# A change to a kernel

A Trainium2 kernel in raw Bass. Each change is traced through the code before it is run; then its result is given, and at the end why.

## The inputs

From the reference program:

~~~python
D_MODEL = 1024
BATCH = 1
SEQ = 256
DEPTH = 2
POOL_WINDOWS = (2, 4, 8, 16)
POOL_WIDTH = 512
POOL_GROUP = POOL_WIDTH // len(POOL_WINDOWS)
N_HEADS = 8
HEAD_DIM = 64
ATTN_WIDTH = N_HEADS * HEAD_DIM
MOBA_BLOCK = 256
MOBA_TOP_K = 3
Q_CHUNK = 64
ROPE_THETA = 10000.0
N_BRANCH = 2
IN_WIDTH = POOL_WIDTH + 3 * ATTN_WIDTH + N_BRANCH * D_MODEL
D_FF = 2816
EPS = 1e-6
NEG = -1e30
GRID_W = 64
NA_HEADS = 8
NA_HEAD_DIM = 64
NA_WIN_ROWS = 8
NA_WIN_COLS = 16
NA_W = NA_HEADS * NA_HEAD_DIM
RET_HEADS = 4
RET_QK_DIM = 128
RET_V_DIM = 256
RET_CHUNK = 128
RET_QK_W = RET_HEADS * RET_QK_DIM
RET_V_W = RET_HEADS * RET_V_DIM
ROPE_BASE = 10000.0
IN_SIZES = (NA_W, NA_W, NA_W, RET_QK_W, RET_QK_W, RET_V_W, RET_V_W, D_MODEL, D_MODEL)
IN_SPLITS = tuple(int(s) for s in np.cumsum(IN_SIZES)[:-1])
D_IN = int(sum(IN_SIZES))
CONV_W = 3
PLE_DIM = 256
LN_EPS = 1e-5
GN_EPS = 1e-6
DEEPNORM_ALPHA = (2.0 * DEPTH) ** 0.25
DEEPNORM_BETA = (8.0 * DEPTH) ** -0.25
def setup_inputs(seed=0):
    out = dict(first_inputs(seed))
    for name, value in second_inputs(seed + 1).items():
        if name != "x":
            out[name + "_2"] = value
    return out
def setup_inputs(seed=0):
    import zlib
    import numpy as np
    out = dict(_drawn_inputs(seed))
    spreads = {}
    factors = {'q_norm': 4.513,
     'k_norm': 4.336,
     'na_rpb_2': 59.161,
     'ret_decay_f_2': 24.512,
     'ret_decay_b_2': 24.624,
     'w_branch_a_2': 2.713,
     'conv_b_2': 8.0}
    for name, (base, spread) in spreads.items():
        noise = np.random.default_rng([zlib.crc32(name.encode()), seed]).standard_normal(out[name].shape)
        drawn = base * np.exp(spread * noise) if base else spread * noise
        out[name] = __import__('jax').numpy.asarray(drawn.astype(out[name].dtype))
    for name, factor in factors.items():
        out[name] = (out[name] * factor).astype(out[name].dtype)
    return out
~~~

## The kernel

This version passes the check below. Parts that the changes do not touch are left out, as marked.

~~~python
from contextlib import ExitStack
import numpy as np
import concourse.bass as bass
from concourse import mybir
F32 = mybir.dt.float32
F32R = mybir.dt.float32r
ACT = mybir.ActivationFunctionType
ALU = mybir.AluOpType
AX_X = mybir.AxisListType.X
P = 128
T = 256
D = 1024
DT = D // P
TT = T // P
DEPTH = 2
D_FF = 2816
PAIRS = D_FF // T
HEADS, HEAD_DIM = 8, 64
HALVES = HEADS // 2
WINDOWS = (2, 4, 8, 16)
POOL_EDGE = max(WINDOWS)
RET_HEADS, RET_QK, RET_V = 4, 128, 256
GRID_W, NA_ROWS, NA_COLS = 64, 8, 16
# ... lines 24 to 37 left out
MIX2 = 42
# ... lines 39 to 42 left out
C_FFN1, C_MIX, C_FFN2, C_GATE, C_SCALE, C_Q, C_K = 0, 8, 16, 24, 40, 44, 45
COLS1 = 46
FT = 2 * D_FF // P
# ... lines 46 to 58 left out
    def __init__(self, sem, hybrid, second=0, setup=0, between=0):
        self.sem = sem
        self.per = (hybrid, second)
        self.before = (setup, setup + DEPTH * hybrid + between)
# ... lines 63 to 65 left out
    def at(self, signal, n):
        return self.layer * signal.per[self.kind] + (signal.before[self.kind] + n)
# ... lines 68 to 78 left out
def hybrid_and_neighbourhood_kernel(nc, xT, stream, cols1, cols2, pool_w, pT, rpb, consts, out):
    ctx = ExitStack()
    with ctx:
# ... lines 82 to 85 left out
        def signal(name, hybrid, second=0, setup=0, between=0):
            return Signal(sem(name), hybrid, second, setup, between)
# ... lines 88 to 91 left out
        in_hi = sb("in_hi", [P, DT, T], F32R)
        in_lo = sb("in_lo", [P, DT, T], F32R)
        att_hi = sb("att_hi", [P, HALVES, T], F32R)
        att_lo = sb("att_lo", [P, HALVES, T], F32R)
        br_hi = sb("br_hi", [P, DT, T], F32R)
        br_lo = sb("br_lo", [P, DT, T], F32R)
# ... lines 98 to 104 left out
        cur = sb("cur", [P, COLS2])
# ... lines 106 to 117 left out
        group = sb("group", [P, 2, TT, 12])
        soft = sb("soft", [P, 2, TT, T])
# ... lines 120 to 123 left out
        area2 = sb("area2", [P, DT, T])
        area3 = sb("area3", [P, DT, T])
        area4 = sb("area4", [P, HEADS * ROW_STEPS * GRID_W])
        area5 = sb("area5", [P, DT, T])
        work = area0
# ... lines 129 to 137 stand in the diff
        u = area4[:, 0:4 * T].rearrange("p (g t) -> p g t", g=4)
        sums = [area4[:, (1 + b) * 4 * T:(2 + b) * 4 * T].rearrange("p (g t) -> p g t", g=4) for b in (0, 1)]
        pool_both = area5[:, 0:4, :].rearrange("p a t -> p (a t)")
        pool_cur = area5[:, 4:6, :].rearrange("p a t -> p (a t)")
        qk_sq = area3[:, 0:4, :].rearrange("p (b a) t -> p b (a t)", b=2)
        silu_g = area4[:, 0:DT * T].rearrange("p (f t) -> p f t", f=DT)
        ret_qk = area2
        ret_v = area3[:, :, :].rearrange("p f t -> p (f t)").rearrange("p (a n) -> p a n", a=TT)
        ret_turn = ret_v[:, :, 3 * T:4 * T]
# ... lines 147 to 152 stand in the diff
        def flat(ap):
            return ap.rearrange("p a t -> p (a t)")
        ident = konst[:, K_IDENT:K_IDENT + P]
        mean_of = konst[:, K_MEAN:K_MEAN + P]
# ... lines 157 to 174 left out
        out_done = sem("out_done")
# ... lines 176 to 180 left out
        xg_ready = signal("xg_ready", 3 * DT, setup=DT)
# ... lines 182 to 194 left out
        gate_taps = signal("gate_taps", 0, PAIRS)
# ... lines 196 to 198 left out
        up_taps = signal("up_taps", 0, PAIRS)
# ... lines 200 to 203 left out
        mix_evac = signal("mix_evac", 16, 32)
        branch_evac = signal("branch_evac", 2, 6)
# ... lines 206 to 219 left out
        pool_in = sem("pool_in")
# ... lines 221 to 227 stand in the diff
        merged_hi = signal("merged_hi", 4, 4)
# ... lines 229 to 240 left out
        xs_hi = signal("xs_hi", 0, 2 * DT, between=DT)
        xs_ready = signal("xs_ready", 0, 2 * DT, between=DT)
# ... lines 243 to 253 left out
        ret_var = signal("ret_var", 0, RET_HEADS)
        ret_rstd = signal("ret_rstd", 0, RET_HEADS)
        ret_o = signal("ret_o", 0, RET_HEADS)
        ret_turned = signal("ret_turned", 0, RET_HEADS)
        ret_y = signal("ret_y", 0, RET_HEADS)
        ret_hi = signal("ret_hi", 0, RET_HEADS)
        ret_ready = signal("ret_ready", 0, RET_HEADS)
        ple_split_hi = signal("ple_split_hi", 0, 1)
        ple_split = signal("ple_split", 0, 1)
# ... lines 263 to 268 stand in the diff
        var_ready = signal("var_ready", 0, 2)
# ... lines 270 to 273 left out
        x_new = signal("x_new", 0, 2 * DT)
        block = ctx.enter_context(nc.Block())
        @block.sync
        def _(sp):
            sp.dma_start(col1[:, :, :].rearrange("p l c -> p (l c)"), cols1).then_inc(col1_in, 16)
            for j in range(HALVES):
                sp.dma_start(flat(x[:, 2 * j:2 * j + 2, :]), xT[:, j * 2 * T:(j + 1) * 2 * T]).then_inc(x_in[j], 16)
            for s in range(SLOTS):
                sp.dma_start(raw[:, s, :], stream[s]).then_inc(raw_full[s], 16)
                if s == 0:
                    sp.dma_start(konst[:, 0:K_COS1], consts[:, 0:K_COS1]).then_inc(matrices_in, 16)
            sp.dma_start(konst[:, K_COS1:CONSTS], consts[:, K_COS1:CONSTS]).then_inc(konst_in, 16)
            sp.dma_start(col2[:, :, :].rearrange("p l c -> p (l c)"), cols2).then_inc(col2_in, 16)
            with sp.Fori(1, STREAM // SLOTS) as n:
                for s in range(SLOTS):
# ... lines 289 to 297 stand in the diff
            pool.memset(eps5, LN_EPS).then_inc(small_set, 1)
# ... lines 299 to 305 left out
            def power(out, base):
                return pool.tensor_tensor(out, base, minus_half.unsqueeze(1).broadcast_to([P, *base.shape[1:]])
                                          if len(base.shape) > 2 else minus_half.broadcast_to([P, TT]), ALU.pow)
            def rest(out, whole, upper):
                return pool.tensor_tensor(out, whole, upper.bitcast(F32), ALU.subtract)
            def norm(here, n):
                pool.wait_ge(ms_ready.sem, here.at(ms_ready, n + 1))
                power(rs[:, :], ms[:, :]).then_inc(rs_ready.sem, 1)
                for k in range(DT):
                    pool.wait_ge(xn_hi.sem, here.at(xn_hi, DT * n + k + 1))
                    rest(in_lo[:, k, :], work_of[n][:, k, :], in_hi[:, k, :]).then_inc(xn_ready.sem, 1)
            def merged_lower(here, merged, upper, lower):
                for j in range(HALVES):
                    pool.wait_ge(merged_hi.sem, here.at(merged_hi, j + 1))
# ... lines 320 to 325 stand in the diff
                    pool.wait_ge(xs_hi.sem, here.at(xs_hi, DT * n + k + 1))
                    rest(br_lo[:, k, :], x[:, k, :], br_hi[:, k, :]).then_inc(xs_ready.sem, 1)
            def sum_squares(here, n):
                first = work_of[n][:, 0:2, :]
                for j in range(1, HALVES):
# ... lines 331 to 333 left out
                    pool.tensor_tensor(first, first, work_of[n][:, 2 * j:2 * j + 2, :], ALU.add).then_inc(sq_sum.sem, 1)
# ... lines 335 to 378 left out
            pool.wait_ge(pool_y.sem, DEPTH)
            load_tables(0, 1)
            with pool.Fori(0, DEPTH) as layer:
                here = Place(1, layer)
                pool.wait_ge(xs_ready.sem, here.at(xs_ready, 0))
                pool.wait_ge(cur_ready.sem, here.at(cur_ready, 1))
                for h in range(RET_HEADS):
                    pool.tensor_tensor(decays[:, h, :], later, cur[:, C_LF + h:C_LF + h + 1].broadcast_to([P, TT * T]),
                                       ALU.mult).then_inc(dist_step.sem, 1)
                    pool.tensor_tensor(backward[:, h, :], earlier, cur[:, C_LB + h:C_LB + h + 1].broadcast_to([P, TT * T]),
                                       ALU.mult).then_inc(dist_step.sem, 1)
                pool.wait_ge(dist_step.sem, here.at(dist_step, 2 * RET_HEADS))
# ... lines 391 to 399 stand in the diff
                pool.wait_ge(ret_y.sem, here.at(ret_y, RET_HEADS))
                pool.wait_ge(ple_split.sem, here.at(ple_split, 1))
                layer_norm(here, 0)
                with pool.If(layer < DEPTH - 1):
                    load_tables(nc.s_assert_within(layer + 1, 1, DEPTH - 1, skip_runtime_bounds_check_because="the If bounds it"),
# ... lines 405 to 407 left out
        def _(act):
            def split_hi(s, uses):
                act.wait_ge(raw_full[s], (uses + 1) * 16)
                act.activation(w_hi[:, s, :], raw[:, s, :], ACT.Copy).then_inc(hi_ready[s], 1)
            def chunk_done(here, c, turn=0):
                act.wait_ge(w_used[c % SLOTS], here.uses(c, turn) + 1)
            def split_after(here, c, turn=0):
                split_hi(c % SLOTS, here.uses(c, turn) + 1)
# ... lines 416 to 436 left out
            def ffn(here, c0, f):
                final = c0 + FFN_CHUNKS - 1
                def step(kind, i, c, turn):
                    if c != final:
                        chunk_done(here, c, turn)
                    if c == c0:
                        norm_mean(here, 2 * f)
                        act.activation(glu_a, banks[4][:, :, :], ACT.Copy).then_inc(gate_out.sem, 1)
                        split_after(here, c, turn)
                        act.wait_ge(gate_scaled.sem, here.at(gate_scaled, 2 * f + 1))
                        act.activation(glu_a, glu_a, ACT.Silu).then_inc(gate_act.sem, 1)
                        norm_upper(here, 2 * f)
                        return
                    if kind == "A":
                        act.activation(glu_a, banks[4][:, :, :], ACT.Silu).then_inc(gate_act.sem, 1)
                    if c == c0 + 1:
                        hidden_upper(here, f * PAIRS)
                    if c == final - 2:
                        hidden_upper(here, f * PAIRS + PAIRS - 1, att_hi)
                    if kind == "D" and c < final - 1:
                        hidden_upper(here, i + (f * PAIRS + 1))
                    if c != final:
                        split_after(here, c, turn)
                ffn_walk(act, c0, step)
            def softmax_exp(here, h, keys, scale):
                act.wait_ge(nmax_ready.sem, here.at(nmax_ready, h + 1))
                b = h % 2
                for a in range(TT):
                    part = soft[:, b, a, 0:keys[a]]
# ... lines 466 to 475 left out
            def attention_out(here, j):
                act.wait_ge(pv_done.sem, here.at(pv_done, 2 * j + 2))
                act.activation(att_hi[:, j, :], banks[7][:, j % 2, :], ACT.Copy).then_inc(att_hi_ready.sem, 1)
# ... lines 479 to 486 left out
            with act.Fori(0, DEPTH) as layer:
                here = Place(0, layer)
                split_hi(2, here.uses(2))
# ... lines 490 to 501 stand in the diff
                    bank = banks[4 + m % 2]
                    if m == 0:
                        norm_mean(here, 1)
                    if m < 4:
                        col = C_Q if m < 2 else C_K
                        act.activation(qk[:, 2 * m:2 * m + 2, :], bank[:, :, :], ACT.Copy, scale=cur[:, col:col + 1]
                                       ).then_inc(mix_evac.sem, 1)
                        if m >= 2:
                            act.wait_ge(qk_ms.sem, here.at(qk_ms, m - 1))
                        act.activation(qk_sq[:, m % 2, :], flat(bank[:, :, :]), ACT.Square).then_inc(qk_sq_ready.sem, 1)
                    elif m < 6:
                        act.activation(v_tok[:, :, (m - 4) * T:(m - 3) * T], bank[:, :, :], ACT.Copy
# ... lines 514 to 521 stand in the diff
                    if 1 <= m < 5:
                        p = m - 1
                        act.wait_ge(qk_ms.sem, here.at(qk_ms, m))
                        for a in range(TT):
                            at = a * 2 * HEADS + 4 * p
                            e = act.activation(qk_var[:, a, 4 * p:4 * p + 4], banks[0][:, 0, at:at + 4], ACT.Identity,
                                               bias=floor[:, a:a + 1] if p < 2 else eps6, scale=float(HEAD_DIM) if p < 2 else 1.0)
                        e.then_inc(qk_var_ready.sem, 1)
                    if m == 10:
                        act.wait_ge(pool_y.sem, here.at(pool_y, 1))
                        for g in range(4):
                            act.activation(br_hi[:, g, :], banks[g // 2][:, g % 2, :], ACT.Copy,
                                           scale=cur[:, C_SCALE + g:C_SCALE + g + 1]).then_inc(pool_hi.sem, 1)
                    if 0 <= m - 8 < HEADS:
                        weights_out(here, m - 8, CAUSAL_KEYS)
                    if m >= 10 and m % 2 == 0 and (m - 10) // 2 < HALVES:
# ... lines 538 to 547 stand in the diff
                    if m >= 20:
# ... lines 549 to 557 stand in the diff
                        if m == 4:
                            act.wait_ge(k_spread.sem, here.at(k_spread, 1))
                        act.activation(k_cols[:, :, :].rearrange("p a (h d) -> p a h d", d=HEAD_DIM),
                                       qk_rs[:, :, 4 * p:4 * p + 4].unsqueeze(3).broadcast_to([P, TT, 4, HEAD_DIM]), ACT.Copy
# ... lines 562 to 573 left out
            with act.Fori(0, DEPTH) as layer:
# ... lines 575 to 577 left out
                def layer_norm(n, col_b, spare=lambda: None):
# ... lines 579 to 581 left out
                    for k in range(DT):
# ... lines 583 to 585 left out
                        act.activation(br_hi[:, k, :], work[:, k, :], ACT.Identity,
                                       bias=cur[:, col_b + k:col_b + k + 1]).then_inc(xs_hi.sem, 1)
# ... lines 588 to 591 left out
                for m in range(MIX2):
                    chunk_done(here, m)
                    bank = banks[4 + m % 2]
# ... lines 595 to 618 left out
                    elif m >= 38:
# ... lines 620 to 622 left out
                        act.activation(ple_gate[:, j % 2, :], flat(bank[:, :, :]), ACT.Sigmoid).then_inc(mix_evac.sem, 1)
# ... lines 624 to 630 left out
                        attention_out(here, (m - 8) // 2)
                    if 0 <= m - 5 < HEADS:
# ... lines 633 to 638 stand in the diff
                        act.wait_ge(ple_in_sem, (layer + 1) * 16)
                        act.activation(ple_hi[:, :, :], ple_in[:, :, :], ACT.Copy).then_inc(ple_split_hi.sem, 1)
                    if 28 <= m < 31:
                        split_after(here, m)
                        merged_upper(here, merged2, br_hi, m - 28)
                    elif m == 31:
                        merged_upper(here, merged2, br_hi, m - 28)
# ... lines 646 to 649 left out
                    elif m == 36:
                        def ple_first():
                            for a in range(2):
                                e = act.activation(ple_out[:, 2 * a:2 * a + 2, :], banks[4 + a][:, :, :], ACT.Copy)
                            e.then_inc(mix_evac.sem, 1)
                            split_after(here, m)
                        layer_norm(0, C_B1, ple_first)
                    elif m == 37:
                        for a in range(2):
# ... lines 659 to 665 stand in the diff
                    if c < CHUNKS[1] - 2:
                        chunk_done(here, c, turn)
                    if kind == "A":
                        for a in range(2):
                            mid = cur[:, bass.ds(i * 2 + (C_TAP + FT + a), 1)]
                            add = cur[:, bass.ds(i * 2 + (C_CONVB + a), 1)]
                            e = act.activation(glu_a[:, a, :], banks[4][:, a, :], ACT.Identity, bias=add, scale=mid)
                        e.then_inc(gate_act.sem, 1)
                    if kind == "B":
                        for a in range(2):
                            mid = cur[:, bass.ds(i * 2 + (C_TAP + FT + FT // 2 + a), 1)]
                            add = cur[:, bass.ds(i * 2 + (C_CONVB + FT // 2 + a), 1)]
# ... lines 678 to 698 left out
        def _(dve):
# ... lines 700 to 705 left out
            def split_after(here, c, turn=0):
                split_lo(c % SLOTS, here.uses(c, turn) + 1)
            def rest(out, whole, upper):
                return dve.tensor_tensor(out, whole, upper.bitcast(F32), ALU.subtract)
# ... lines 710 to 724 left out
            def ffn(here, c0, f, gains, n_next, next_gains):
                final = c0 + FFN_CHUNKS - 1
                def step(kind, i, c, turn):
                    if c != final:
                        chunk_done(here, c, turn)
                    if c == c0:
                        factor = rstd_norm.unsqueeze(1).broadcast_to([P, 2, T])
                        norm_factor(here, 2 * f)
                        dve.wait_ge(gate_out.sem, here.at(gate_out, f + 1))
                        dve.tensor_tensor(glu_a, glu_a, factor, ALU.mult).then_inc(gate_scaled.sem, 1)
                        norm(here, 2 * f, gains)
                        dve.wait_ge(gate_act.sem, here.at(gate_act, f * PAIRS + 1))
                        dve.tensor_tensor(glu_a, glu_a, factor, ALU.mult).then_inc(gate_scaled.sem, 1)
                        split_after(here, c, turn)
                        return
                    if kind == "B":
                        if c == c0 + 1:
                            dve.wait_ge(gate_scaled.sem, here.at(gate_scaled, 2 * f + 2))
                        else:
                            dve.wait_ge(gate_act.sem, here.at(gate_act, i + (f * PAIRS + 1)))
                            dve.wait_ge(hid_ready.sem, here.at(hid_ready, i + f * PAIRS))
                        dve.tensor_tensor(hidden, glu_a, banks[5][:, :, :], ALU.mult).then_inc(prod_ready.sem, 1)
                    if c == c0 + 1:
                        hidden_lower(here, f * PAIRS)
                    if c == final - 2:
                        hidden_lower(here, f * PAIRS + PAIRS - 1, att_hi, att_lo)
                    if kind == "D" and c < final - 1:
                        hidden_lower(here, i + (f * PAIRS + 1))
                    if c < final - 1:
                        split_after(here, c, turn)
                    elif c == final:
                        for j in range(HALVES):
                            if j < HALVES - 1:
                                dve.wait_ge(acc_done.sem, here.at(acc_done, f * (HALVES - 1) + j + 1))
                            else:
                                chunk_done(here, c)
                            two = x[:, 2 * j:2 * j + 2, :]
                            dve.scalar_tensor_tensor(out=two, in0=banks[j][:, :, :], scalar=0.5, in1=two, op0=ALU.mult,
                                                     op1=ALU.add).then_inc(x_ready.sem, 1)
                            if j >= 1:
                                xg_lower(here, n_next, next_gains, [j - 1])
                        xg_lower(here, n_next, next_gains, [HALVES - 1])
                        split_after(here, c - 1)
                ffn_walk(dve, c0, step)
# ... lines 769 to 795 left out
            def attention_lower(here, j):
                dve.wait_ge(att_hi_ready.sem, here.at(att_hi_ready, j + 1))
                rest(att_lo[:, j, :], banks[7][:, j % 2, :], att_hi[:, j, :]).then_inc(att_ready.sem, 1)
            def turn_pairs(here, n, two, turned, cos, sin, bank):
                dve.wait_ge(qk_rot.sem, here.at(qk_rot, n + 1))
                dve.tensor_tensor(turned[:, :, :], bank[:, :, :], table(sin), ALU.mult).then_inc(qk_sin.sem, 1)
                dve.tensor_tensor(two, two, table(cos), ALU.mult).then_inc(qk_cos.sem, 1)
# ... lines 803 to 808 stand in the diff
            dve.wait_ge(col1_in, 16)
            next_gains(0)
            dve.wait_ge(gain_ready.sem, 1)
            for j in range(HALVES):
                dve.wait_ge(x_in[j], 16)
                dve.sem_inc(x_ready.sem, 1)
# ... lines 815 to 817 left out
            with dve.Fori(0, DEPTH) as layer:
# ... lines 819 to 827 left out
                for m in range(MIX1):
# ... lines 829 to 842 left out
                    if m in (4, 5):
# ... lines 844 to 846 left out
                        dve.tensor_tensor(two, two, banks[p][:, :, :], ALU.mult).then_inc(k_normed.sem, 1)
                    if m == 10:
                        dve.wait_ge(pool_hi.sem, here.at(pool_hi, 4))
                        for g in range(4):
                            e = dve.scalar_tensor_tensor(out=br_lo[:, g, :], in0=banks[g // 2][:, g % 2, :],
# ... lines 852 to 871 stand in the diff
                            if j == 2:
# ... lines 873 to 880 stand in the diff
                                              ).then_inc(merged_ready.sem, 1)
                    if m >= 20:
                        j = m - 20
                        two = x[:, 2 * j:2 * j + 2, :]
                        dve.tensor_tensor(two, two, banks[j][:, :, :], ALU.add).then_inc(x_ready.sem, 1)
                        if j >= 1:
                            xg_lower(here, 2, cur[:, C_FFN2:C_FFN2 + DT], [j - 1])
                    if 0 < m < MIX1 - 2:
                        split_after(here, c)
                xg_lower(here, 2, cur[:, C_FFN2:C_FFN2 + DT], [HALVES - 1])
# ... lines 891 to 899 stand in the diff
            dve.tensor_scalar(steps[3], last, 0.0, None, ALU.min).then_inc(decay_step, 1)
            dve.wait_ge(decay_step, 1)
            dve.tensor_tensor(last[:, :, 0:RET_HEADS], steps[3][:, :, 0:RET_HEADS], steps[2][:, :, 0:RET_HEADS],
# ... lines 903 to 906 left out
            with dve.Fori(0, DEPTH) as layer:
                here = Place(1, layer)
                dve.wait_ge(xs_hi.sem, here.at(xs_hi, 0))
# ... lines 910 to 922 left out
                for m in range(MIX2):
# ... lines 924 to 936 left out
                    if 0 <= m - 15 < RET_HEADS:
# ... lines 938 to 942 left out
                        dve.scalar_tensor_tensor(out=flat(softT[:, h % 2, :, :]), in0=flat(banks[2 + h % 2][:, :, :]),
                                                 scalar=RET_QK ** -0.5, in1=decays[:, h, :], op0=ALU.mult, op1=ALU.mult
                                                 ).then_inc(ret_p.sem, 1)
                    if 0 <= m - 18 < RET_HEADS:
                        h = m - 18
# ... lines 948 to 956 stand in the diff
                        dve.wait_ge(ret_pv.sem, here.at(ret_pv, h + 1))
                        for a in range(TT):
                            e = dve.bn_stats(group[:, b, a, 0:6], banks[b][:, a, :])
# ... lines 960 to 982 left out
                    if 28 <= m < 32:
                        j = m - 28
                        f = 2 * j
                        part = gates2[:, f:f + 2, :]
# ... lines 987 to 1069 left out
        def _(pe):
# ... lines 1071 to 1112 left out
            def spread(out, cols):
                for a in range(TT):
                    e = pe.matmul(out[:, a * P:(a + 1) * P], cols(a), ident, start=True, stop=True, skip_group_check=True)
# ... lines 1116 to 1122 stand in the diff
                        at = k * D + t * P
                        e = product(acc[t], w_hi[:, s, at:at + P], w_lo[:, s, at:at + P], att_hi[:, k, :],
# ... lines 1125 to 1141 stand in the diff
                        if kind == "A":
                            pe.wait_ge(read_gate.sem, here.at(read_gate, i + f * PAIRS))
                        elif c != c0 + 1:
                            pe.wait_ge(read_up.sem, here.at(read_up, i + f * PAIRS))
                        features(c, two(banks[4 if kind == "A" else 5]), hi, lo, DT)
                ffn_walk(pe, c0, step)
# ... lines 1148 to 1182 left out
            with pe.Fori(0, DEPTH) as layer:
# ... lines 1184 to 1213 left out
                for m in range(MIX1):
# ... lines 1215 to 1240 stand in the diff
                    elif m == 20:
                        features(c, two(banks[m - 20]), in_hi, in_lo, DT, k_first=lambda k: pe.wait_ge(
# ... lines 1243 to 1286 left out
                        weigh_values(here, m - 9, CAUSAL_KEYS)
# ... lines 1288 to 1299 stand in the diff
                        for a in range(TT):
                            e = pe.matmul(banks[7][:, 0, a:a + 1], work[:, f, a * P:(a + 1) * P], mean_of[:, 0:1],
                                          start=f == 0 and a == 0, stop=f == DT - 1, skip_group_check=True)
                    e.then_inc(var_ready.sem, 1)
                def ln_factor(n):
                    pe.wait_ge(ln_rs.sem, here.at(ln_rs, n + 1))
# ... lines 1306 to 1311 stand in the diff
                    bank = banks[4 + m % 2]
                    take(here, m)
                    if 2 <= m < 22:
                        pe.wait_ge(mix_evac.sem, here.at(mix_evac, m - 1))
                    elif m == 22:
                        pe.wait_ge(ret_ready.sem, here.at(ret_ready, RET_HEADS))
                    elif m in (24, 25):
                        pe.wait_ge(mix_evac.sem, here.at(mix_evac, m - 3))
                    elif m == 28:
                        pe.wait_ge(branch_evac.sem, here.at(branch_evac, 1))
# ... lines 1322 to 1341 left out
                    elif 28 <= m < 32:
                        features(m, two(banks[m % 2]), in_hi, in_lo, DT)
# ... lines 1344 to 1353 stand in the diff
                        if m == 36:
# ... lines 1355 to 1395 left out
                    if 0 <= m - 18 < RET_HEADS:
                        h = m - 18
                        pe.wait_ge(ret_o.sem, here.at(ret_o, h + 1))
                        if h >= 1:
                            pe.wait_ge(ret_y.sem, here.at(ret_y, h))
                        for f in range(2):
                            for a in range(TT):
                                e = pe.transpose(banks[6][:, f, a * P:(a + 1) * P], soft[:, h % 2, a, f * P:(f + 1) * P], ident)
                        e.then_inc(ret_turned.sem, 1)
                def up_start(c):
                    if c == MIX2:
# ... lines 1407 to 1413 stand in the diff
def _constants():
# ... lines 1415 to 1438 left out
    col = p % GRID_W
# ... lines 1440 to 1446 left out
def _tile(w, rows, cols):
    part = w[rows, cols]
# ... lines 1449 to 1454 left out
        at = i * T + (D_FF if kind == "B" else 0)
# ... lines 1456 to 1460 left out
def _columns(w, n, first=0):
    return [_tile(w, slice(None), slice(first + i * T, first + (i + 1) * T)) for i in range(n)]
def _stream(a):
    chunks = []
# ... lines 1465 to 1473 stand in the diff
    for l in range(DEPTH):
        w = a["w_in_2"][l]
        chunks += _columns(w, 22)
        chunks += [_tile(a["w_branch_a_2"][l], slice(None), slice(i * wide, (i + 1) * wide)) for i in range(2)]
# ... lines 1478 to 1527 left out
~~~

## The check

Each version is built for the chip and then run in the instruction-level simulator with its race detector on. The run must end, and the outputs must be finite and agree with the reference within bounds. A version can fail by a data race, a semaphore race, a deadlock, NaN or inf, wrong values, a read of memory that it has not written, or a refusal by the build. The simulator fills memory that was never written with NaN and refuses most reads of bytes that still belong to an earlier tile.

## Change 1, to the kernel above

~~~diff
--- before.py
+++ after.py
@@ -129,9 +129,9 @@
         work_of = (area0, area2, area0, area0)
         qk = area0
         v_tok = area1
-        gates1 = area2
+        gates1 = (area2, area3)
         gates2 = area0
-        merged1, merged2 = area3, area2
+        merged1, merged2 = area2, area2
         glu_a = area2[:, 0:2, :]
         glu_b = area2[:, 2:4, :]
         hidden = area2[:, 4:6, :]
@@ -147,6 +147,7 @@
         ple_out = area3
         ple_gate = area1
         backward = area3[:, :, :].rearrange("p (h m) t -> p h (m t)", h=RET_HEADS)
+        z_pairs = area5[:, 0:2, :]
         decays = area5[:, :, :].rearrange("p (h m) t -> p h (m t)", h=RET_HEADS)
         banks = [ctx.enter_context(nc.psum_tensor(f"bank{b}", [P, 2, T], F32)) for b in range(8)]
         rstd_norm, rstd_ln = banks[6][:, 1, :], banks[7][:, 1, :]
@@ -221,7 +222,7 @@
         pool_y = signal("pool_y", 1)
         pool_hi = signal("pool_hi", 4)
         pool_ready = signal("pool_ready", 1)
-        sig_ready = signal("sig_ready", 1)
+        sig_ready = signal("sig_ready", 2)
         attn_pair = signal("attn_pair", 1)
         part_ready = signal("part_ready", 4, 8)
         merged_ready = signal("merged_ready", 4, 4)
@@ -263,6 +264,7 @@
         ple_mul = signal("ple_mul", 0, 4)
         base_ready = signal("base_ready", 0, 4)
         z_ready = signal("z_ready", 0, 2 * HALVES)
+        z_sum = signal("z_sum", 0, 4)
         mu_ready = signal("mu_ready", 0, 2)
         c_ready = signal("c_ready", 0, 2 * DT)
         c_sq = signal("c_sq", 0, 2 * DT)
@@ -289,9 +291,10 @@
                     sp.wait_ge(lo_ready[s], n)
                     sp.dma_start(raw[:, s, :], stream[bass.ds(n * SLOTS + s, 1)].rearrange("a p n -> (a p) n")
                                  ).then_inc(raw_full[s], 16)
-            sp.wait_ge(x_new.sem, DEPTH * 2 * DT)
-            sp.dma_start(out, flat(x[:, :, :])).then_inc(out_done, 16)
-            sp.wait_ge(out_done, 16)
+            for j in range(HALVES):
+                sp.wait_ge(x_new.sem, (2 * DEPTH - 1) * DT + 2 * j + 2)
+                sp.dma_start(out[:, j * 2 * T:(j + 1) * 2 * T], flat(x[:, 2 * j:2 * j + 2, :])).then_inc(out_done, 16)
+            sp.wait_ge(out_done, HALVES * 16)
         @block.gpsimd
         def _(pool):
             pool.memset(eps6, EPS).then_inc(small_set, 1)
@@ -320,6 +323,12 @@
                     rest(lower[:, 2 * j:2 * j + 2, :], merged[:, 2 * j:2 * j + 2, :], upper[:, 2 * j:2 * j + 2, :]
                          ).then_inc(merged_lo.sem, 1)
             def layer_norm(here, n):
+                for j in (1, 2):
+                    pool.wait_ge(z_ready.sem, here.at(z_ready, HALVES * n + j + 1))
+                    if j == 2:
+                        pool.wait_ge(z_sum.sem, here.at(z_sum, 2 * n + 1))
+                    pool.tensor_tensor(z_pairs, x[:, 0:2, :] if j == 1 else z_pairs, x[:, 2 * j:2 * j + 2, :], ALU.add
+                                       ).then_inc(z_sum.sem, 1)
                 pool.wait_ge(ln_var.sem, here.at(ln_var, n + 1))
                 power(rs[:, :], ms[:, :]).then_inc(ln_rs.sem, 1)
                 for k in range(DT):
@@ -391,9 +400,16 @@
                 for h in range(RET_HEADS):
                     pool.tensor_tensor(decays[:, h, :], decays[:, h, :], backward[:, h, :], ALU.add
                                        ).then_inc(dist_ready.sem, 1)
-                for h in range(RET_HEADS):
-                    pool.wait_ge(ret_var.sem, here.at(ret_var, h + 1))
-                    power(group[:, h % 2, :, 11:12], group[:, h % 2, :, 10:11]).then_inc(ret_rstd.sem, 1)
+                for n in range(RET_HEADS + 2):
+                    if n < RET_HEADS:
+                        h = n
+                        pool.wait_ge(ret_var.sem, here.at(ret_var, h + 1))
+                        power(group[:, h % 2, :, 11:12], group[:, h % 2, :, 10:11]).then_inc(ret_rstd.sem, 1)
+                    if n >= 2:
+                        h = n - 2
+                        pool.wait_ge(ret_hi.sem, here.at(ret_hi, h + 1))
+                        rest(in_lo[:, 2 * h:2 * h + 2, :], soft[:, h % 2, :, :], in_hi[:, 2 * h:2 * h + 2, :]
+                             ).then_inc(ret_ready.sem, 1)
                 pool.wait_ge(ple_split_hi.sem, here.at(ple_split_hi, 1))
                 rest(ple_lo[:, :, :], ple_in[:, :, :], ple_hi[:, :, :]).then_inc(ple_split.sem, 1)
                 merged_lower(here, merged2, br_hi, br_lo)
@@ -490,12 +506,6 @@
                 ffn(here, 0, 0)
                 norm_input(here, 1, cur[:, C_MIX:C_MIX + DT], range(HALVES))
                 split_hi(2, here.uses(FFN_CHUNKS + 2))
-                def gate_leaves(j, branch, bank, func):
-                    for a in range(2):
-                        f = 2 * j + a
-                        col = C_GATE + DT * branch + f
-                        e = act.activation(gates1[:, f, :], bank[:, a, :], func, bias=cur[:, col:col + 1])
-                    e.then_inc(mix_evac.sem, 1)
                 for m in range(MIX1):
                     c = FFN_CHUNKS + m
                     chunk_done(here, c)
@@ -514,8 +524,13 @@
                                        ).then_inc(mix_evac.sem, 1)
                     elif m < 8:
                         act.activation(u[:, 2 * (m - 6):2 * (m - 5), :], bank[:, :, :], ACT.Copy).then_inc(mix_evac.sem, 1)
-                    elif m < 12:
-                        gate_leaves(m - 8, 0, bank, ACT.Identity)
+                    elif m < 16:
+                        branch, j = (m - 8) // HALVES, (m - 8) % HALVES
+                        for a in range(2):
+                            f = 2 * j + a
+                            col = C_GATE + DT * branch + f
+                            e = act.activation(gates1[branch][:, f, :], bank[:, a, :], ACT.Identity, bias=cur[:, col:col + 1])
+                        e.then_inc(mix_evac.sem, 1)
                     if m == 0:
                         split_after(here, c)
                         norm_upper(here, 1)
@@ -538,10 +553,6 @@
                         attention_out(here, (m - 10) // 2)
                     if 0 <= m - 7 < HEADS:
                         softmax_exp(here, m - 7, CAUSAL_KEYS, lambda a: qk_rs[:, a, m - 7:m - 6])
-                    if 14 <= m < 18:
-                        if m == 14:
-                            act.wait_ge(branch_evac.sem, here.at(branch_evac, 2))
-                        gate_leaves(m - 14, 1, bank, ACT.Sigmoid)
                     if m == 18:
                         for j in range(HALVES):
                             merged_upper(here, merged1, in_hi, j)
@@ -549,9 +560,10 @@
                         norm_input(here, 2, cur[:, C_FFN2:C_FFN2 + DT], [m - 20])
                     if 0 < m < MIX1 - 1:
                         split_after(here, c)
-                    if m == 11:
-                        act.wait_ge(mix_evac.sem, here.at(mix_evac, 12))
-                        act.activation(gates1[:, :, :], gates1[:, :, :], ACT.Sigmoid).then_inc(sig_ready.sem, 1)
+                    if m in (15, 16):
+                        gates = gates1[m - 15]
+                        act.wait_ge(mix_evac.sem, here.at(mix_evac, 12 + 4 * (m - 15)))
+                        act.activation(gates[:, :, :], gates[:, :, :], ACT.Sigmoid).then_inc(sig_ready.sem, 1)
                     if m in (3, 4):
                         p = m - 1
                         act.wait_ge(qk_rs_ready.sem, here.at(qk_rs_ready, p + 1))
@@ -633,6 +645,7 @@
                         softmax_exp(here, m - 5, ALL_KEYS, lambda a: 1.0)
                     if 0 <= m - 18 < RET_HEADS:
                         h = m - 18
+                        split_after(here, m)
                         act.wait_ge(ret_y.sem, here.at(ret_y, h + 1))
                         act.activation(in_hi[:, 2 * h:2 * h + 2, :], soft[:, h % 2, :, :], ACT.Copy).then_inc(ret_hi.sem, 1)
                     if m == 24:
@@ -659,7 +672,7 @@
                             e = act.activation(ple_out[:, 4 + 2 * a:6 + 2 * a, :], banks[2 + a][:, :, :], ACT.Copy)
                         e.then_inc(mix_evac.sem, 1)
                         split_after(here, m)
-                    else:
+                    elif not 0 <= m - 18 < RET_HEADS:
                         split_after(here, m)
                 def step(kind, i, c, turn):
                     final = c == CHUNKS[1] - 1
@@ -803,6 +816,8 @@
                 dve.wait_ge(qk_sin.sem, here.at(qk_sin, n + 1))
                 dve.wait_ge(qk_cos.sem, here.at(qk_cos, n + 1))
                 dve.tensor_tensor(two, two, turned[:, :, :], ALU.add).then_inc(qk_ready.sem, 1)
+            dve.sem_inc(xs_hi.sem, DT)
+            dve.sem_inc(xs_ready.sem, DT)
             def next_gains(l):
                 dve.tensor_copy(gain1[:, :], col1[:, bass.ds(l, 1), C_FFN1:C_FFN1 + DT].rearrange("p a c -> p (a c)")
                                 ).then_inc(gain_ready.sem, 1)
@@ -852,20 +867,20 @@
                                                          scalar=cur[:, C_SCALE + g:C_SCALE + g + 1],
                                                          in1=br_hi[:, g, :].bitcast(F32), op0=ALU.mult, op1=ALU.subtract)
                         e.then_inc(pool_ready.sem, 1)
-                    if m in (12, 13):
-                        if m == 12:
+                    if m in (16, 17):
+                        if m == 16:
                             dve.wait_ge(sig_ready.sem, here.at(sig_ready, 1))
                         for a in range(2):
-                            f = 4 * (m - 12) + 2 * a
-                            e = dve.tensor_tensor(merged1[:, f:f + 2, :], gates1[:, f:f + 2, :],
-                                                  banks[4 * (m - 12) + a][:, :, :], ALU.mult)
+                            f = 4 * (m - 16) + 2 * a
+                            part = merged1[:, f:f + 2, :]
+                            e = dve.tensor_tensor(part, part, banks[f // 2][:, :, :], ALU.mult)
                         e.then_inc(branch_evac.sem, 1)
                     if m >= 10 and m % 2 == 0 and (m - 10) // 2 < HALVES:
                         attention_lower(here, (m - 10) // 2)
                     if 0 <= m - 7 < HEADS:
                         softmax_weights(here, m - 7)
                     if m == 18:
-                        dve.wait_ge(mix_evac.sem, here.at(mix_evac, 16))
+                        dve.wait_ge(sig_ready.sem, here.at(sig_ready, 2))
                         dve.wait_ge(branch_evac.sem, here.at(branch_evac, 2))
                         for j in range(HALVES):
                             f = 2 * j
@@ -873,8 +888,8 @@
                                 dve.wait_ge(attn_pair.sem, here.at(attn_pair, 1))
                             elif j == 3:
                                 chunk_done(here, c + 1)
-                            part = gates1[:, f:f + 2, :]
-                            dve.tensor_tensor(part, part, banks[(0, 1, 4, 5)[j]][:, :, :], ALU.mult
+                            part = gates1[1][:, f:f + 2, :]
+                            dve.tensor_tensor(part, part, banks[(4, 5, 2, 3)[j]][:, :, :], ALU.mult
                                               ).then_inc(part_ready.sem, 1)
                             dve.wait_ge(part_ready.sem, here.at(part_ready, j + 1))
                             dve.tensor_tensor(merged1[:, f:f + 2, :], merged1[:, f:f + 2, :], part, ALU.add
@@ -891,9 +906,6 @@
                 split_after(here, FFN_CHUNKS + MIX1 - 2)
                 split_lo(2, here.uses(FFN_CHUNKS + MIX1 + 2))
                 ffn(here, FFN_CHUNKS + MIX1, 1, cur[:, C_FFN2:C_FFN2 + DT], 3, gain1)
-            dve.wait_ge(xg_ready.sem, xg_ready.before[1])
-            dve.sem_inc(xs_hi.sem, DT)
-            dve.sem_inc(xs_ready.sem, DT)
             steps = [decay[:, n, :].rearrange("p (l c) -> p l c", l=DEPTH) for n in range(4)]
             last = col2[:, :, C_LF:COLS2]
             dve.wait_ge(decay_scal, 3)
@@ -948,9 +960,6 @@
                         dve.wait_ge(ret_turned.sem, here.at(ret_turned, h + 1))
                         dve.tensor_tensor(soft[:, h % 2, :, :], banks[6][:, :, :], silu_g[:, 2 * h:2 * h + 2, :], ALU.mult
                                           ).then_inc(ret_y.sem, 1)
-                        dve.wait_ge(ret_hi.sem, here.at(ret_hi, h + 1))
-                        rest(in_lo[:, 2 * h:2 * h + 2, :], soft[:, h % 2, :, :], in_hi[:, 2 * h:2 * h + 2, :]
-                             ).then_inc(ret_ready.sem, 1)
                     if 0 <= m - 16 < RET_HEADS:
                         h = m - 16
                         b = h % 2
@@ -1116,7 +1125,7 @@
                 return e
             def spread_factor(out):
                 return spread(out, lambda a: rs[:, a:a + 1].broadcast_to([P, P]))
-            def ffn_final(here, c, f, between):
+            def ffn_final(here, c, f):
                 s = c % SLOTS
                 for t in range(DT):
                     for k in range(2):
@@ -1125,17 +1134,13 @@
                                     att_lo[:, k, :], start=False, stop=k == 1)
                     if t % 2:
                         e.then_inc(acc_done.sem if t < DT - 1 else w_used[s], 1)
-                        if between and t >= 3:
-                            between(t // 2 - 1)
-                if between:
-                    between(HALVES - 1)
-            def ffn(here, c0, f, start, hi, lo, read_gate, read_up, between=None):
+            def ffn(here, c0, f, start, hi, lo, read_gate, read_up):
                 def step(kind, i, c, turn):
                     take(here, c, turn)
                     if kind == "D":
                         pe.wait_ge(hid_ready.sem, here.at(hid_ready, i + (f * PAIRS + 1)))
                         if c == c0 + FFN_CHUNKS - 1:
-                            ffn_final(here, c, f, between)
+                            ffn_final(here, c, f)
                         else:
                             features(c, acc, hid_hi, hid_lo, 2, fresh=c == c0 + 4, stop=False)
                     elif not (c0 <= c < c0 + 3 and start(c)):
@@ -1215,26 +1220,21 @@
                     c = FFN_CHUNKS + m
                     bank = banks[4 + m % 2]
                     take(here, c)
-                    if 2 <= m < 12:
+                    if 2 <= m < 16:
                         pe.wait_ge(mix_evac.sem, here.at(mix_evac, m - 1))
-                    elif m == 12:
+                    elif m == 16:
                         pe.wait_ge(pool_ready.sem, here.at(pool_ready, 1))
-                    elif m == 13:
-                        pe.wait_ge(mix_evac.sem, here.at(mix_evac, 12))
-                    elif m in (14, 15):
-                        pe.wait_ge(branch_evac.sem, here.at(branch_evac, 2))
-                    elif m in (16, 17):
-                        pe.wait_ge(mix_evac.sem, here.at(mix_evac, m - 3))
                     elif m == 18:
+                        pe.wait_ge(mix_evac.sem, here.at(mix_evac, 16))
                         pe.wait_ge(att_ready.sem, here.at(att_ready, HALVES))
                     elif m == 19:
-                        pe.wait_ge(mix_evac.sem, here.at(mix_evac, 16))
+                        pe.wait_ge(branch_evac.sem, here.at(branch_evac, 2))
                     if m < 3:
                         norm_start(1, FFN_CHUNKS)(c)
                     elif m in (4, 5):
                         tokens(c, bank, in_hi, in_lo)
-                    elif m in (12, 13, 18, 19):
-                        at = 4 * (m % 6 if m < 18 else m - 18)
+                    elif 16 <= m < 20:
+                        at = (0, 2, 4, 2)[m - 16]
                         outs = two(banks[at]) + two(banks[at + 1])
                         hi, lo = (br_hi, br_lo) if m < 18 else (att_hi, att_lo)
                         features(c, outs, hi, lo, HALVES, tile_done=second_half if m == 19 else None)
@@ -1288,12 +1288,14 @@
                 ffn(here, FFN_CHUNKS + MIX1, 1, norm_start(2, FFN_CHUNKS + MIX1), in_hi, in_lo, gate_act, prod_ready)
             with pe.Fori(0, DEPTH) as layer:
                 here = Place(1, layer)
-                def mean(n, j):
-                    pe.wait_ge(z_ready.sem, here.at(z_ready, HALVES * n + j + 1))
-                    for f in (2 * j, 2 * j + 1):
-                        e = pe.matmul(banks[6][:, 0, :], mean_of, x[:, f, :], start=f == 0, stop=f == DT - 1)
-                    if j == HALVES - 1:
-                        e.then_inc(mu_ready.sem, 1)
+                def mean(n):
+                    pe.wait_ge(z_sum.sem, here.at(z_sum, 2 * n + 2))
+                    for f in range(2):
+                        pe.matmul(banks[6][:, 0, :], mean_of, z_pairs[:, f, :], start=f == 0, stop=False)
+                    pe.wait_ge(z_ready.sem, here.at(z_ready, HALVES * (n + 1)))
+                    for f in (DT - 2, DT - 1):
+                        e = pe.matmul(banks[6][:, 0, :], mean_of, x[:, f, :], start=False, stop=f == DT - 1)
+                    e.then_inc(mu_ready.sem, 1)
                 def variance(n):
                     for f in range(DT):
                         pe.wait_ge(c_sq.sem, here.at(c_sq, DT * n + f + 1))
@@ -1306,6 +1308,8 @@
                     spread_factor(rstd_ln).then_inc(ln_rstd.sem, 1)
                 def settled(n):
                     def wait(k):
+                        if n < 0:
+                            pe.wait_ge(xg_ready.sem, xg_ready.before[1] - DT + k + 1)
                         pe.wait_ge(xs_ready.sem, here.at(xs_ready, DT * n + k + 1))
                     return wait
                 for m in range(MIX2):
@@ -1344,10 +1348,8 @@
                     elif 32 <= m < 36:
                         features(m, two(banks[m - 32]), br_hi, br_lo, DT, k_first=None if m > 32 else lambda k: pe.wait_ge(
                             merged_lo.sem, here.at(merged_lo, k // 2 + 1)))
-                        if m > 32:
-                            mean(0, m - 33)
                         if m == 35:
-                            mean(0, HALVES - 1)
+                            mean(0)
                     elif m in (36, 37):
                         at = 4 if m == 36 else 2
                         outs = two(banks[at]) + two(banks[at + 1])
@@ -1407,7 +1409,8 @@
                         pe.wait_ge(mix_evac.sem, here.at(mix_evac, 32))
                         features(c, two(banks[4]), br_hi, br_lo, DT)
                     return c == MIX2
-                ffn(here, MIX2, 0, up_start, br_hi, br_lo, gate_taps, up_taps, lambda j: mean(1, j))
+                ffn(here, MIX2, 0, up_start, br_hi, br_lo, gate_taps, up_taps)
+                mean(1)
                 variance(1)
                 ln_factor(1)
     return nc
@@ -1465,9 +1468,8 @@
     for l in range(DEPTH):
         w, wide = a["w_in"][l], 4 * P
         chunks += _ffn_chunks(a["ffn1_w_gate_up"][l], a["ffn1_w_down"][l])
-        chunks += _columns(w, 6, 512) + _columns(w, 2) + _columns(w, 4, 2048)
+        chunks += _columns(w, 6, 512) + _columns(w, 2) + _columns(w, 8, 2048)
         chunks += [_tile(a["w_branch_pool"][l], slice(None), slice(i * wide, (i + 1) * wide)) for i in range(2)]
-        chunks += _columns(w, 4, 3072)
         chunks += [_tile(a["w_branch_attn"][l], slice(None), slice(i * wide, (i + 1) * wide)) for i in range(2)]
         chunks += _columns(a["w_out"][l], 4)
         chunks += _ffn_chunks(a["ffn2_w_gate_up"][l], a["ffn2_w_down"][l])
~~~

### Trace

1. The hunks in order.
- Buffers: `gates1` becomes (area2, area3), `merged1` moves to area2, and `z_pairs` is area5[:, 0:2].
- Signals: `sig_ready` has 2 per layer, and `z_sum` has 4 per second-kind layer.
- SP: the output goes out in four DMAs on `x_new`.
- Pool: `layer_norm` adds x pairs, and the retention loop gains the `in_lo` subtraction.
- ACT: gates run at m=8..15, sigmoids at m=15 and 16, and the split comes earlier at m=18..21 of the second kind.
- DVE: `xs_hi` and `xs_ready` are raised at the start, pool products move to m=16,17, attention products use banks 4,5,2,3, and the retention rest is removed.
- PE: waits, banks, `mean` and `settled` change.
- Stream: the gate columns are merged.

2. Stream. The old count is 6+2+4+2+4+2+4 = 24. The new count is 6+2+8+2+2+4 = 24. `_columns(w, 8, 2048)` covers 2048..4095, which is the old 2048 and 3072 groups. Chunk m=16,17 is pool, 18,19 attention, 20..23 `w_out`. The PE branches match.

3. `mix_evac`. Each m=0..15 gives one increment, 16 in all, matching the constant 16. PE at m waits m-1, the evacuation of chunk m-2 in the same bank, up to m=15 waiting for 14. At m=18 it writes banks 4,5 after `mix_evac` 16. Both banks are free.

4. Banks 0..3. m=16 gives at=0, after `pool_ready`, when DVE has finished with `banks[g // 2]`. m=17 gives at=2. Could attention still read banks 2,3? Softmax ends at m=14 and `weights_out` at m=15, and `weigh_values(here, m - 9, ...)` covers head 7 at m=16. Its input waits are left out, but it needs the copied weights, so earlier scores have been consumed. DVE reads `banks[f // 2]`: f=0,2 are banks 0,1 and f=4,6 are banks 2,3. m=19 rewrites banks 2,3 after `branch_evac` 2. At m=18 DVE reads 4,5, then 2 after `attn_pair`, then 3 after `chunk_done(here, c + 1)`. m=22 writes bank 2 only after m=20 has waited for all four `merged_lo`, behind the `part_ready` reads.

5. Gates. ACT at m=15 waits 12 and turns gates1[0] into sigmoids (`sig_ready` 1); at m=16 it waits 16 for gates1[1] (2). DVE waits 1 at m=16 and 2 at m=18. Area2 is first the gate, then the product in place, then the sum after `branch_evac` 2. Are area3 tenants gone by ACT's m=12? `qk_sq` ends at m=3, and the qk mean squares are waited for by m=4. The further area3 aliases, `ret_v`, `ret_turn`, `ple_out` and `backward`, are used in the second kind. `glu_a` overwrites area2 only after PE consumed `w_out`, hence after the merged splits.

6. Early increments. For layer 0 of kind 1, `xs_hi` at 0 is 8, supplied now at the start. PE lost the implied wait on `xg_ready`. `xg_ready.before[1]` is 8 + 2*24 = 56, so `xg_ready.before[1] - DT + k + 1` runs 49..56, exactly the last group. The paired xs wait is k+1 = 1..8. Layer 1 asks xs for 17..24 and gets real increments. Pool's decays write still waits for `cur_ready` 1; its producer is not printed. ACT and Pool increments of xs come much later than DVE's first ones, through real dependences.

7. Mean. In `layer_norm` n=0, Pool waits `z_ready` 2 and writes x pair 0 + pair 1 (`z_sum` 1), then waits 3 and 1, adds pair 2 (`z_sum` 2). PE waits 2, reads two slices, waits `z_ready` 4, and reads x slices 6,7. All eight slices enter once. For n=1 the waits are 6, 7 and 8, `z_sum` 3 and 4. The rewrite of `z_pairs` follows PE's n=0 reads through `mu_ready` and `ln_var`. The next layer's decays wait for the xs of n=1. Decays reads at m=15..18 precede z. The matmul is fp32 from SBUF into bank 6; start is on the first only, and `variance` uses bank 7.

8. Output. `x_new` ends at 32. The waits are 24+2j+2 = 26, 28, 30, 32. Four increments of 16 make the final wait 64, met only when all four DMAs have landed.

9. Retention progress. Pool order is rstd0, rstd1, rstd2, rest0, rstd3, rest1, rest2, rest3. DVE gives y0 then var2 at m=18, and y1 then var3 at m=19. rest0 needs `ret_hi` 1, which ACT gives at m=18 after `ret_y` 1. No cycle appears: ACT's earlier split needs only its raw chunk. PE at m=22 waits `ret_ready` 4, supplied by Pool.

10. Retention reuse. Head 2's normalised values must land in `soft[:, 0]`, since PE transposes `soft[:, h % 2, ...]` after `ret_o`. ACT and now Pool read head 0's product there. DVE formerly waited `ret_hi` and did the subtraction itself; both are gone. `ret_rstd` 3 is sent before rest0, so it orders nothing here. The writer of `ret_o` and its waits are left out. A wait on `ret_ready` h-1 there would cover both ACT and Pool reads; without it this is a race. Is such a self-wait this code's habit? In the FFN, DVE waits `hid_ready` before rewriting `hidden`, though its own `hidden_lower` was the last reader, so the habit exists. The point stays open, and is neither proved nor closed by printed lines.

11. `in_lo` writes by Pool. `in_hi` h is written by ACT in the same window as before, and Pool waits for it. Earlier PE reads of the old `in_lo` come before the same retention chain. The engine change needs no PSUM access: soft, `in_hi` and `in_lo` are all SBUF, legal for Pool.

12. Weighing. Counts, banks, stream order, mean and output hold. The riskiest new access is Pool's read of `soft[:, h % 2]` against head h+2's write; its closing line, if present, is unseen. With no printed fault certain, the forecast leans to a pass, with a data race on `soft` as the main alternative.

Verdict before the run: it passes the check (chance of passing: 62 in 100).

### Result

The version failed with a data race.

~~~text
RaceCondition: Single-core race (core 0)
WRITE(soft) without proper synchronization with prior op READ(soft) which is Pool instruction #160, but this WRITE is only synchronized with Pool instructions through #159.
Prior Instruction I-430 :  PL TensorTensor wait:S[ret_hi]>=R[Pool_tmp_417] out=[dt.float32r@in_lo_set:[[2048, 128], [1, 512]]] in=[dt.float32@soft_set:[[1024, 128], [1, 512]], dt.float32@in_hi_set:[[2048, 128], [1, 512]]] op=AluOpType.subtract  update:S[ret_ready]++1
Current Instruction I-2980 : DVE TensorScalarPtr wait:S[ret_rstd]>=R[DVE_tmp_2939] out=[dt.float32@soft_set:[[1024, 128], [1, 256]]] in=[dt.float32@bank0_set:[[512, 128], [1, 256]], dt.float32@group_set+6:[[48, 128], [1, 1]], dt.float32@group_set+11:[[48, 128], [1, 1]]] op0=AluOpType.subtract reverse0=False op1=AluOpType.mult reverse1=False apply_transpose=False is_tensor_scalar_addr=False is_scalar_tensor_tensor=False is_tensor_tensor_scan=False negate_second_output=False 
~~~

## Trying a fix

Step 10 names this fault: Pool's `soft` read (I-430, #160) is unordered against DVE's head h+2 write (I-2980), whose `ret_rstd` wait reaches only #159. DVE must wait on `ret_ready`; before statistics, that needs Pool's subtraction ahead of `power`, or both deadlock.

~~~diff
--- before.py
+++ after.py
@@ -402,8 +402,4 @@
                                        ).then_inc(dist_ready.sem, 1)
                 for n in range(RET_HEADS + 2):
-                    if n < RET_HEADS:
-                        h = n
-                        pool.wait_ge(ret_var.sem, here.at(ret_var, h + 1))
-                        power(group[:, h % 2, :, 11:12], group[:, h % 2, :, 10:11]).then_inc(ret_rstd.sem, 1)
                     if n >= 2:
                         h = n - 2
@@ -411,4 +407,8 @@
                         rest(in_lo[:, 2 * h:2 * h + 2, :], soft[:, h % 2, :, :], in_hi[:, 2 * h:2 * h + 2, :]
                              ).then_inc(ret_ready.sem, 1)
+                    if n < RET_HEADS:
+                        h = n
+                        pool.wait_ge(ret_var.sem, here.at(ret_var, h + 1))
+                        power(group[:, h % 2, :, 11:12], group[:, h % 2, :, 10:11]).then_inc(ret_rstd.sem, 1)
                 pool.wait_ge(ple_split_hi.sem, here.at(ple_split_hi, 1))
                 rest(ple_lo[:, :, :], ple_in[:, :, :], ple_hi[:, :, :]).then_inc(ple_split.sem, 1)
@@ -964,4 +964,6 @@
                         h = m - 16
                         b = h % 2
+                        if h >= 2:
+                            dve.wait_ge(ret_ready.sem, here.at(ret_ready, h - 1))
                         dve.wait_ge(ret_pv.sem, here.at(ret_pv, h + 1))
                         for a in range(TT):
~~~

At m=18 DVE issues y0, then waits for `ret_ready` 1; ACT's `ret_hi` 1 lets Pool subtract without needing head 2's variance, so no cycle appears. Head 3 waits for 2 in the same way. Since Pool waits for `ret_hi`, ACT's read of `soft` is covered too. All counts stay unchanged. The remaining risk is a hidden later fault, in the layer-norm sums on `z_pairs`, the second layer or the final output. Chance of passing: 82 in 100.

The patched version passed the check.

The pass bears out the missing order (not run on a chip). The patch cures the fault and keeps Pool's subtraction, but it orders more than the fault needs: Pool's read of `soft` now precedes both Pool's next `power` and DVE's statistics of heads 2 and 3. The wait is needed only before the write into `soft`, in left-out lines. The deadlock claim rests on a likely `ret_var` increment there. Neither hunk ran alone: the reorder may already suffice, since the write waits for `ret_rstd`, which Pool now raises after its subtraction. So the try's statement that DVE must wait on `ret_ready` is not shown.

## Why change 1 failed

The rule comes from the message: an increment covers its queue only up to its own instruction. Before the change, DVE's `ret_hi` wait and its own subtraction stood between product 0 and head 2's write, and protected ACT's read too.

A chip could go wrong here too: the Trainium skill's architecture page calls unsynced concurrent access between engines a real hazard, and a late read would put values made from head 2's bytes into head 0's part of `in_lo` (not run).

The trace in hindsight. Step 10 found the exact place. It then allowed that DVE might wait `ret_ready`, by analogy with `hid_ready` in the FFN, and step 12 turned that into a forecast of a pass.

The analogy was weak. The diff deletes `dve.wait_ge(ret_hi.sem, here.at(ret_hi, h + 1))` and adds no DVE wait in its place. In the earlier version that wait covered ACT's read, and DVE's later waits before head 2's write, `ret_rstd` among them, covered its own subtraction, so a further `ret_ready` wait was not needed there.

Step 9 listed Pool's order, with rstd2 before rest0. That order also bears on an assumed `ret_ready` wait: placed before head 2's statistics it would likely deadlock, so it would have had to stand after them. Step 11 checked the order of `in_hi` and `in_lo` and the memories, but not when Pool's read of `soft` ends. ACT's read of the same half was likewise exposed, likely a second pair; the patched version covers it, because Pool's subtraction waits for `ret_hi`. The other counts hold on recount.

To carry over. When a read of a reused buffer moves to another engine, the waits that covered it on its old engine may no longer do so. Find the wait, or chain of waits, that orders the next write of those bytes after the new read. A signal sent earlier on the reader's queue does not cover it.
